# A change to a kernel

A Trainium2 kernel in raw Bass. Each change is traced through the code before it is run; then its result is given, and at the end why.

## The inputs

From the reference program:

~~~python
D_MODEL = 1024
BATCH = 1
SEQ = 512
DEPTH = 1
HEAD_DIM = 64
N_SB = 4
N_MOBA = 4
N_FOX = 4
N_DSA = 4
BRANCH_W = 4 * HEAD_DIM
N_BRANCH = 4
Q_BLOCK = 128
MOBA_BLOCK = 256
MOBA_TOPK = 3
MOBA_Q_CHUNK = 32
DSA_TOPK = 256
IDX_HEADS = 8
IDX_DIM = 32
T5_BUCKETS = 32
T5_MAX_DIST = 128
D_FF = 2816
CONV_W = 3
RMS_EPS = 1e-6
NEG_BIG = -1e30
IN_SIZES = (
    [BRANCH_W] * 3
    + [BRANCH_W] * 3
    + [BRANCH_W] * 3 + [N_FOX]
    + [BRANCH_W, HEAD_DIM, HEAD_DIM]
    + [IDX_HEADS * IDX_DIM, IDX_DIM, IDX_HEADS]
)
P_IN = int(sum(IN_SIZES))
IN_SPLITS = tuple(int(v) for v in np.cumsum(IN_SIZES)[:-1])
DEPTH_2 = 2
MIX_WIDTH = D_MODEL
N_GROUPS = 4
GROUP_WIDTH = MIX_WIDTH // N_GROUPS
EPS = 1e-6
ROPE_THETA = 10000.0
MLA_HEADS = 4
MLA_NOPE = 64
MLA_ROPE = 32
MLA_V = GROUP_WIDTH // MLA_HEADS
MLA_Q_LORA = 256
MLA_KV_LORA = 128
ATTN_BLOCK = 128
SG_HEADS = 4
SG_CHUNK = 128
SG_HALF = GROUP_WIDTH
HG_HEADS = 4
HG_KEY = 128
HG_VAL = GROUP_WIDTH // HG_HEADS
RET_QK = 64
def setup_inputs(seed=0):
    out = dict(first_inputs(seed))
    for name, value in second_inputs(seed + 1).items():
        if name != "x":
            out[name + "_2"] = value
    return out
def setup_inputs(seed=0):
    import zlib
    import numpy as np
    out = dict(_drawn_inputs(seed))
    spreads = {}
    factors = {}
    for name, (base, spread) in spreads.items():
        noise = np.random.default_rng([zlib.crc32(name.encode()), seed]).standard_normal(out[name].shape)
        drawn = base * np.exp(spread * noise) if base else spread * noise
        out[name] = __import__('jax').numpy.asarray(drawn.astype(out[name].dtype))
    for name, factor in factors.items():
        out[name] = (out[name] * factor).astype(out[name].dtype)
    return out
~~~

## The kernel

This version passes the check below. Parts that the changes do not touch are left out, as marked.

~~~python
import itertools
from contextlib import ExitStack
import numpy as np
import concourse.bass as bass
from concourse import mybir
F32 = mybir.dt.float32
F32R = mybir.dt.float32r
BF16 = mybir.dt.bfloat16
U8 = mybir.dt.uint8
I32 = mybir.dt.int32
ACT = mybir.ActivationFunctionType
ALU = mybir.AluOpType
AX = mybir.AxisListType
P = 128
S = 512
TT = S // P
D = 1024
DC = D // P
# ... lines 19 to 22 left out
LAYERS = 2
# ... lines 24 to 36 left out
A_COLS = dict(sbq=0, sbk=256, sbv=512, mbq=768, mbk=1024, mbv=1280, fxq=1536, fxk=1792, fxv=2048,
              fxf=2304, dsq=2308, dsk=2564, dsv=2628, ixq=2692, ixk=2948, ixw=2980)
B_COLS = dict(cq=0, ckv=256, zu=416, zv=672, hq=928, hf=1440, hi=1952, hg=2208,
              rq=2464, rk=2720, rv=2976, rg=3232)
SB_BEHIND = ("mbq", "mbk", "mbv", "dsq", "ix", "dsf", "fxq", "fxk")
ROUNDS = [(2 * u, 2 * u + 1) for u in range(16)] + [(32 + u,) for u in range(16)]
# ... lines 43 to 50 stand in the diff
L_ROWS = dict(ffn1=0, mix=8, q=16, kv=18, sg=19, lb=21, hg=25, ret=27, ffn2=29, ple=37)
L_NROWS = 45
BEHIND = {0: ("branch", 0, 0), 1: ("gate", 0, 1, 0), 2: ("gate", 0, 1, 1), 3: ("branch", 0, 1), 4: ("gate", 0, 2, 0),
          5: ("gate", 0, 2, 1), 6: ("branch", 0, 2), 7: ("table", 0), 8: ("gate", 0, 3, 0), 9: ("gate", 0, 3, 1),
          10: ("branch", 0, 3), 11: ("table", 1), 12: ("gate", 1, 0, 0), 13: ("gate", 1, 0, 1), 15: ("table", 2),
          16: ("gate", 1, 1, 0), 17: ("gate", 1, 1, 1), 18: ("branch", 1, 0), 19: ("table", 3), 20: ("branch", 1, 1),
          21: ("gate", 1, 2, 0), 22: ("gate", 1, 2, 1), 23: ("branch", 1, 2), 24: ("gate", 1, 3, 0),
          25: ("gate", 1, 3, 1), 26: ("branch", 1, 3), 27: ("gate", 2, 0, 0), 29: ("gate", 2, 0, 1),
          30: ("gate", 2, 1, 0), 31: ("gate", 2, 1, 1), 32: ("gate", 3, 0, 0), 33: ("gate", 3, 0, 1),
          34: ("branch", 2, 0), 35: ("branch", 2, 1), 36: ("gate", 2, 2, 0), 37: ("gate", 2, 2, 1),
          38: ("branch", 2, 2), 39: ("gate", 2, 3, 0), 40: ("gate", 2, 3, 1), 41: ("branch", 2, 3),
          43: ("gate", 3, 1, 0), 44: ("gate", 3, 1, 1), 46: ("gate", 3, 2, 0), 47: ("gate", 3, 2, 1)}
AHEAD = [("gate", 0, 0, 0), ("gate", 0, 0, 1)]
LAST = [("gate", 3, 3, 0), ("branches", 3, 0), ("gate", 3, 3, 1), ("branches", 3, 2)]
def head_block(u):
    return 2 * (u // (2 * TT)) + u % 2, u % (2 * TT) // 2
def ready(unit):
    if unit == 0:
        return ("gate", 0, 0)
# ... lines 70 to 127 left out
    key = [np.exp((P - 1 - p).astype(f32) * g) for g in lg]
# ... lines 129 to 148 left out
    def up(self, *what):
        self.n += self.unit
        if what:
            self.same(*what)
        return self.sem, self.unit
# ... lines 154 to 157 left out
    def at(self, *what):
        known = self.book.known
        if known is None:
            return self.sem, 1
        name, n = known.marks[what]
        return self.book.sems[name], n
    def last(self):
        return self.sem, self.n
def program(nc, x, out, k, scratch, book):
# ... lines 167 to 191 left out
    sb("between", [P, 40])
# ... lines 193 to 197 left out
    def C(name, rows=slice(0, P)):
# ... lines 199 to 201 left out
    def area(n, at=None):
# ... lines 203 to 221 left out
    sbq, sbk = chunks(area(1024)), chunks(area(1024))
    sbv = area(1024).rearrange("p (i d) -> p i d", i=TT)
    zlog = area(1024)
    mbq, mbk, fxq, fxk, dsq = (chunks(area(1024)) for _ in range(5))
    mbv, fxv = (area(1024).rearrange("p (i d) -> p i d", i=TT) for _ in range(2))
# ... lines 227 to 245 left out
    def operand(at, n=DC):
        return chunks(ar[:, at:at + n * S], n)
    yh, yl = operand(0), operand(4096)
    mh, ml = operand(9216), operand(13312)
# ... lines 250 to 270 left out
    outrow = area(4096, 8192).rearrange("p (i d) -> p i d", i=TT)
# ... lines 272 to 276 left out
    zu, zv = chunks(area(1024)), area(1024).rearrange("p (i d) -> p i d", i=TT)
# ... lines 278 to 280 left out
    hgate = chunks(area(1024))
# ... lines 282 to 320 left out
    bank = [ctx.enter_context(nc.psum_tensor(f"bank{i}", [P, S], F32)) for i in range(8)]
    SC, PT, OB = bank[4:6], bank[6], bank[7]
# ... lines 323 to 329 left out
    T = Engine(book, book.sems["tensor_done"], "tensor_done")
    V = Engine(book, book.sems["vector_done"], "vector_done")
    A = Engine(book, book.sems["scalar_done"], "scalar_done")
    Q = Engine(book, book.sems["stores"], "stores")
# ... lines 334 to 343 left out
    Q.unit = 16
    pair_of = {}
    out_of = {}
    done_at = {}
# ... lines 348 to 351 left out
    def _(sp):
        def load(dst, src, *what):
            sp.dma_start(dst, src).then_inc(*loads.up(*what))
        def rowload(dst, src, n):
            load(dst[0:n, :], src.rearrange("(c q) -> c q", q=P))
        def piece(*parts):
            s = load_at.n % 2
            for dst, src in parts:
                if load_at.n >= 2:
                    sp.wait_ge(split, 2 * load_at.n - 2)
                sp.dma_start(dst(raw[:, s, :]), src).then_inc(landed[s], 16)
            assert len(parts) == 2
            load_at.up()
        def whole(w, c0):
            def half(a):
# ... lines 367 to 383 left out
        def row(dst, src, n, *what):
            sp.dma_start(dst[0:n, :], src.rearrange("(c q) -> c q", q=P)).then_inc(*row_loads.up(*what))
        w = k["w_in"][0]
        sp.dma_start(const[:, 0:P], k["const"][:, 0:P]).then_inc(*first_loads.up())
        sp.dma_start(rows_a[0:8, :], k["norm_mix_g"][0].rearrange("(c q) -> c q", q=P)).then_inc(*first_loads.up("first"))
# ... lines 389 to 395 left out
        sp.dma_start(t5_in[0:32, :], k["t5_bias"]).then_inc(*row_loads.up())
        sp.dma_start(onehot[0:32, :], k["onehot"][0:32, :]).then_inc(*row_loads.up())
# ... lines 398 to 404 left out
        sp.dma_start(foxb[0:4, :], k["fox_b_f"].rearrange("a h -> h a")).then_inc(*row_loads.up("rows"))
        whole(w, A_COLS["sbk"] + P)
        sp.dma_start(const[:, P:], k["const"][:, P:]).then_inc(*const_load.up("const"))
# ... lines 408 to 424 left out
        def ffn(w_gate, w_up, w_down, between=None):
# ... lines 426 to 430 left out
            def half(g):
# ... lines 432 to 440 left out
        up = k["w_up"][0]
        ffn(up[:, 0:FF], up[:, FF:2 * FF], k["w_down"][0])
        for l in range(LAYERS):
# ... lines 444 to 448 left out
            def tables(n):
                if n == 2:
                    sp.wait_ge(*Q.at("added", "c", DC - 1))
                    load(pos_i.bitcast(I32), k["positions_2"].to_broadcast([P, S]), "pos")
                if n == 8:
                    sp.wait_ge(*Q.at("pos_in"))
# ... lines 455 to 474 left out
            slab(w, B_COLS["zv"])
            sp.wait_ge(*Q.at("gms", "h", 1, l))
            load(sgw, at_layer("sg_w_s").rearrange("(h t) s -> t h s", h=NH))
            load(sgb[0:NH, :], at_layer("sg_b_s"), "sg", l)
            for name in ("rg", "hg"):
                slab(w, B_COLS[name])
            proj("lout", at_layer("w_out"))
            def ple_input(n):
                if n == FC + 8:
                    sp.wait_ge(*Q.at("hidden", f"g{l}", FC - 1))
# ... lines 485 to 487 left out
            for j in range(4):
                slab(pg, j * 256)
                if j % 2 == 0:
# ... lines 491 to 497 stand in the diff
    @block.gpsimd
    def _(pool):
        for n in range(book.known.pieces if book.known else 4):
# ... lines 501 to 508 left out
            for q in range(4):
                c = slice(q * PIECE // 4, (q + 1) * PIECE // 4)
# ... lines 511 to 513 left out
    def _(pe):
        slabs = {}
        turn = [0]
        def slab_start(key, wide=False, ring=2, by_banks=False):
            s = (turn[0] + 1) % (3 if wide else ring)
            turn[0] = s
            out_of[key] = slabs.get(s)
            if s in slabs:
                by_banks = by_banks and slabs[s][0] in BY_BANKS
                pe.wait_ge(*T.at("evac0" if by_banks else "evac", *slabs[s]))
            slabs[s] = key
            pair_of[key] = s
            return s
# ... lines 527 to 532 left out
        def piece_used(ins, *what):
            ins.then_inc(*used.up(*what))
            used_at.up()
        def products(psum, cols, rhs, wait=True, middle=None, whole=True):
            last = len(rhs) - 1
            if wait:
                piece_split(1)
            for i, (xhi, xlo) in enumerate(rhs):
                pe.matmul(psum, cols(wh, i), xhi, start=(i == 0), stop=False)
                ins = pe.matmul(psum, cols(wh, i), xlo, start=False, stop=False)
            if whole:
                ins.then_inc(rounded_read, 1)
            if middle:
                middle()
            if wait:
                piece_split(2)
            for i, (xhi, xlo) in enumerate(rhs):
                ins = pe.matmul(psum, cols(wl, i), xhi, start=False, stop=(i == last))
            return ins
        def piece_cols(c0=0, width=P, n=P):
            p = used_at.n % 2
            return lambda w, i: w[:, p, i * width + c0:i * width + c0 + n]
        def gemm_fm(key, rhs, ready=None, order=range(DC), wide=False, late=DC):
            if ready is None:
                for b in range(2):
                    gemm_half(key, rhs, b, wide)
                return
            for _ in fm_steps(key, rhs, ready, order, wide, late):
                pass
        def fm_steps(key, rhs, ready, order, wide, late):
# ... lines 563 to 569 left out
            for at, end, b in steps:
                o = bank[2 * s + b][:, :]
                ahead = late == DC and (at, b) == (0, 1)
                if at == 0:
                    pe.wait_ge(split, 2 * used_at.n + 2 * b + (1 if ahead else 2))
                for i in order[at:end]:
# ... lines 576 to 578 left out
                    c = slice(i * P, i * P + P)
# ... lines 580 to 584 left out
                    if not ahead:
                        ins = pe.matmul(o, w_lo, xhi, start=False, stop=(i == order[-1]))
                if ahead:
                    pe.wait_ge(split, 2 * used_at.n + 2 * b + 2)
                    for i in order[at:end]:
                        ins = pe.matmul(o, wl[:, (p + b) % 2, i * P:i * P + P], rhs[i][0], start=False, stop=False)
                if end == DC:
# ... lines 592 to 599 stand in the diff
        def token_major(s, rhs, cols, both_parts=None, middle=None, pieces=2, key=None):
            last = len(rhs) - 1
            for tiles in ((0, 2), (1, 3)):
                out = {i: bank[2 * s + i // 2][:, i % 2 * 256:i % 2 * 256 + 256] for i in tiles}
                for i in tiles:
                    if i == 2 and key:
                        second_bank(key)
                    t = slice(i * P, i * P + P)
                    for j, (xhi, xlo) in enumerate(rhs):
                        pe.matmul(out[i], xhi[:, t], cols(wh, j), start=(j == 0), stop=False)
                        ins = pe.matmul(out[i], xlo[:, t], cols(wh, j), start=False, stop=False)
                if tiles[0] == 1:
# ... lines 612 to 615 left out
                for i in tiles:
                    for j, (xhi, _) in enumerate(rhs):
                        ins = pe.matmul(out[i], xhi[:, i * P:i * P + P], cols(wl, j), start=False, stop=(j == last))
                if middle and tiles[0] == 0:
                    middle()
            return ins
        def gemm_tm(key, rhs, middle=None):
# ... lines 623 to 634 left out
        def grains_fm(key, rhs, ring=2):
# ... lines 636 to 655 left out
        def grains_tm(key, rhs, ring=2):
# ... lines 657 to 686 left out
        xk, yk, mk = parts(xh, xl, DC), parts(yh, yl, DC), parts(mh, ml, DC)
        def squares(tag, psum, n=0):
            pe.wait_ge(*T.at("acc", tag, n))
            pe.matmul(psum[:, :], ones[:, 0, :], total[:, n, :], start=True, stop=True).then_inc(*T.up("ms", tag, n))
# ... lines 691 to 706 left out
        def attention(tag, score, value, between, begun, behind):
            def scores(u):
                hh, i = head_block(u)
                if u >= 2:
                    pe.wait_ge(*T.at("score_used", tag, u - 2))
                score(SC[u % 2], hh, i).then_inc(*T.up("score", tag, u))
            scores(0)
            scores(1)
            begun()
            for u in range(NH * TT):
                hh, i = head_block(u)
                pe.wait_ge(*T.at("prob", tag, u))
                if u >= 1:
                    pe.wait_ge(*T.at("probT", tag, u - 1))
                p = lprob[:, u % 2, :]
                for j in range(i + 1):
                    ins = pe.transpose(PT[:, j * P:j * P + P], p[:, j * P:j * P + P], ident)
                ins.then_inc(*T.up("turned", tag, u))
                if u + 2 < NH * TT:
                    scores(u + 2)
                between(u)
                if u % 2:
                    pe.wait_ge(*T.at("probT", tag, u))
                    pair_values(u, value, lprobT).then_inc(*T.up("pv", tag, u))
                behind(u)
# ... lines 732 to 812 left out
        def second_slab(key):
# ... lines 814 to 830 left out
            pe.wait_ge(*T.at("rows"))
# ... lines 832 to 835 left out
            pe.transpose(PT[:, 264:264 + n], rows_l[0:n, :], ident[0:n, 0:n]).then_inc(*T.up("cols_turned"))
# ... lines 837 to 846 left out
        tiles = {}
        def latent_values():
# ... lines 849 to 852 left out
            ins.then_inc(*T.up("gemm", "dst"))
        def behind(names, key, u, middle=None):
# ... lines 855 to 859 left out
            if u == 2:
                pe.wait_ge(*T.at("evac", "sbv"))
# ... lines 862 to 878 left out
        def values_around(first_scores):
            def middle():
                rank_one_first()
                pe.wait_ge(*T.at("evac", "sbk"))
# ... lines 883 to 906 left out
        def branch(key, rhs2, wide=False, middle=None):
# ... lines 908 to 913 left out
        def branches(key, j, rhs2):
            banks = []
            piece_split(1)
            for c in range(4):
# ... lines 918 to 923 left out
                psum, cols = banks[c], piece_cols(c * P, 512)
# ... lines 925 to 929 left out
            for c, psum in enumerate(banks):
# ... lines 931 to 933 left out
                if c == 1:
                    ins.then_inc(*T.up("gemm", *key, j))
            piece_used(ins, "gemm", *key, j + 1)
        def decay_table(hh):
# ... lines 938 to 940 left out
            pe.matmul(bank[2 * s][:, :], one[:, 1, hh, :], cum[0:NH, :], start=True, stop=True)\
                .then_inc(*T.up("gemm", "fxt", hh))
# ... lines 943 to 946 left out
        pe.wait_ge(*T.at("evac", "ix"))
# ... lines 948 to 980 left out
        def ffn(tag, rhs, after, far, between=lambda q, kk: None):
# ... lines 982 to 988 left out
            for q in range(4):
                s = slab_start((tag, "d", q), True)
                for kk in range(FC // 2):
# ... lines 992 to 1021 left out
                    else:
# ... lines 1023 to 1025 left out
                        second(0).then_inc(*T.up("gemm0", tag, "d", q))
# ... lines 1027 to 1036 left out
        for l in range(LAYERS):
# ... lines 1038 to 1050 left out
            def key_rotation():
                s = slab_start(("rot", 2, l))
                pe.wait_ge(*T.at("evac", "ckv", l))
                pe.matmul(bank[2 * s][:, :], C("swap32", slice(64, 96)), kpe, start=True, stop=True)\
                    .then_inc(*T.up("gemm", "rot", 2, l))
                done_at["rot", 2, l] = now[0]
                yield "end"
            def query_rotation():
# ... lines 1059 to 1062 left out
                ins.then_inc(*T.up("gemm", "rot", 0, l))
# ... lines 1064 to 1066 left out
            def latent_queries():
# ... lines 1068 to 1073 left out
                ins.then_inc(*T.up("gemm", "uq", 0, l))
# ... lines 1075 to 1083 left out
            def latent_keys():
# ... lines 1085 to 1088 left out
                ins.then_inc(*T.up("gemm", "uk", l))
# ... lines 1090 to 1109 left out
            def spatial_mix(c):
                if c == 0:
                    pe.wait_ge(*T.at("zv_normed", l))
                    pe.wait_ge(*T.at("ms_read", "r", 0, l))
# ... lines 1114 to 1153 left out
            def off_blocks(hh, part):
                if part == 0:
# ... lines 1156 to 1158 left out
                    if hh == 3:
                        pe.wait_ge(*T.at("ms_read", "h", 0, l))
# ... lines 1161 to 1169 left out
            def recurrence_out(hh):
                r = hh % 2 * HD
                where = {(1, 0): 0, (2, 1): 1, (3, 2): 2, (2, 0): 3, (3, 1): 4, (3, 0): 5}
                if hh == 0:
                    pe.wait_ge(*T.at("evac", "hi", l))
                    pe.wait_ge(*T.at("ms_read", f"kv{l}"))
# ... lines 1176 to 1187 left out
            def mean_square(tag, c, psum, src):
                pe.wait_ge(*T.at("gsq", tag, c, l))
                pe.matmul(psum[:, :], C("group"), src, start=True, stop=True).then_inc(*T.up("gms", tag, c, l))
            for n in range(UNITS):
# ... lines 1192 to 1203 left out
                if n == 6:
                    pe.wait_ge(*T.at("ms_read", f"q{l}"))
# ... lines 1206 to 1249 left out
            def ret_out(*heads_of):
                if heads_of[0] == 0:
                    pe.wait_ge(*T.at("rqd", l))
                if heads_of[0] == 2:
                    pe.wait_ge(*T.at("gout", "r", 0, l))
# ... lines 1255 to 1271 left out
            lout_first = fm_steps((f"lout{l}", 0), lout_in, f"lout{l}", LOUT_ORDER, True, 2)
            def between(u):
                now[0] = LATENT + u
                if u >= 14:
                    if u == 14:
                        turn[0] = 1
                    pe.wait_ge(*T.at("score_used", f"ml{l}", u))
# ... lines 1279 to 1310 left out
                if u == 1:
                    pe.wait_ge(*T.at("ms_read", "h", 1, l))
# ... lines 1313 to 1319 left out
            attention(f"ml{l}", score_mla, lambda hh, j: mv[j // 2][:, j % 2, hh * HD:hh * HD + HD], between,
                      recurrence_ends, behind_values)
            assert done_at["hg", l] == LATENT + 11, done_at
            proj(f"lout{l}", lout_in, LOUT_ORDER, lout_first)
            def ple_turn(q, kk):
                if (q, kk) in ((2, 5), (3, 7)):
# ... lines 1326 to 1329 left out
                    for i in range(TT):
                        ins = pe.transpose(OB[:, i * P:i * P + P], pin[:, i, c * P:c * P + P], ident)
                    ins.then_inc(*T.up("p_turned", l, c))
            ffn(f"g{l}", yk, f"f2{l}", True, ple_turn)
            def out_turn(c):
                pe.wait_ge(*T.at("scaled", c))
                if c >= 2:
                    pe.wait_ge(*T.at("out_row", c - 2))
# ... lines 1338 to 1345 stand in the diff
                if j % 2 == 0:
                    branches(("branch", f"p{l}"), j, parts(op_hi, op_lo, 2))
                if l == LAYERS - 1 and j:
# ... lines 1349 to 1367 stand in the diff
        def copy_tm(key, dst, f=ACT.Copy):
            copy_pair(key, [dst[:, 2 * b:2 * b + 2, :].rearrange("p i d -> p (i d)") for b in range(2)], f=f)
        def first_parts(tag, src, dst, ready="xn", begin=0, scale=1.0):
            for i, a in enumerate(src):
# ... lines 1372 to 1376 left out
        def normed_input(tag, after, c, gain, dst, first_gain=None):
            act.wait_ge(*A.at("added", after, c))
            act.activation(dst[:, c, :], h[:, c, :], ACT.Copy, scale=gain[:, c:c + 1]).then_inc(*A.up("xh", tag, c))
            square(tag, c)
# ... lines 1381 to 1383 left out
        def square(tag, c):
            if c >= 2:
                act.wait_ge(*A.at("summed", tag, max(c - 2, 1)))
            act.activation(sq[:, c % 2, :], h[:, c, :], ACT.Square).then_inc(*A.up("sq", tag, 0, c))
# ... lines 1388 to 1395 left out
        def root(psum, *what, log=nrm[:, 0, :], y=nrm[:, 1, :]):
            ln_exp()
            act.wait_ge(*A.at(*what))
            act.activation(log, psum, ACT.Ln, bias=eps[:, 0:1]).then_inc(*A.up())
            act.wait_ge(*A.last())
            act.activation(y, log, ACT.Exp, scale=-0.5).then_inc(*A.up("rt", *what[1:]))
# ... lines 1402 to 1408 stand in the diff
                if u >= 2:
                    act.wait_ge(*A.at("turned", tag, u - 2))
# ... lines 1411 to 1420 stand in the diff
                act.wait_ge(*A.at("turned", tag, u))
                act.activation(lprobT[:, u % 2, 0:n], PT[:, 0:n], ACT.Copy).then_inc(*A.up("probT", tag, u))
                if copy_first:
                    expo(u + 1)
                if between:
                    between(u)
                if u % (2 * TT) == 2 * TT - 1:
                    c = u // (2 * TT)
                    act.wait_ge(*A.at("pv", tag, u))
                    act.activation(cq[:, c, :], OB[:, :], ACT.Copy).then_inc(*A.up("o", tag, c))
        def attentions(tags, between):
# ... lines 1432 to 1440 left out
            for v in range(len(tags) * m):
# ... lines 1442 to 1446 left out
                act.activation(probT[:, u % 2, 0:n], PT[:, 0:n], ACT.Copy).then_inc(*A.up("probT", tag, u))
# ... lines 1448 to 1451 left out
        def out_half(tag, u, b):
# ... lines 1453 to 1458 left out
            act.activation(attn[:, c, :], OB[:, :], ACT.Copy).then_inc(*A.up("o", tag, c))
            act.wait_ge(*A.last())
            act.activation(op_hi[:, b % 2 * 2 + c, :], attn[:, c, :], ACT.Copy).then_inc(*A.up("branch_first", b, c))
        def gate_on(b, g, dst):
# ... lines 1463 to 1465 left out
            for c in range(2):
                act.activation(dst[:, c, :], bank[2 * s + c][:, :], other_table(ACT.Tanh), scale=0.5)\
                    .then_inc(*A.up("evac" if c else "evac0", "gate", b, g))
# ... lines 1469 to 1489 left out
        def stick_breaking():
# ... lines 1491 to 1503 left out
            for u in range(NH * TT):
# ... lines 1505 to 1512 left out
                act.activation(probT[:, u % 2, 0:n], PT[:, 0:n], ACT.Copy).then_inc(*A.up("probT", "sb", u))
# ... lines 1514 to 1546 left out
        act.activation(pcol[:, DC:A_NROWS], PT[:, DC:A_NROWS], ACT.Copy).then_inc(*A.up())
        act.activation(convw.rearrange("p j c -> p (j c)"), PT[:, 128:128 + 6 * FC], ACT.Copy).then_inc(*A.up())
        act.activation(lcol[:, :], PT[:, 264:264 + n], ACT.Copy).then_inc(*A.up("cols_in"))
        act.wait_ge(*A.at("t5a"))
        act.activation(t5_rev[0:8, P:P + S], OB[0:8, :], ACT.Copy).then_inc(*A.up("t5_kept"))
# ... lines 1552 to 1555 left out
        def first_values():
            act.wait_ge(*A.at("rcol_mix"))
            act.activation(rcol[:, :], OB[:, 0:TT], ACT.Copy).then_inc(*A.up("rcol_mix_in"))
            s = evac_start(("sbv",))
            act.wait_ge(*A.at("rcol_mix_in"))
            for i in range(TT):
                act.activation(sbv[:, i, :], bank[2 * s + i // 2][:, i % 2 * 256:i % 2 * 256 + 256], ACT.Copy,
                               scale=rcol[:, i:i + 1])\
                    .then_inc(*A.up(*(() if i % 2 == 0 else ("evac" if i == TT - 1 else "evac0", "sbv"))))
# ... lines 1565 to 1598 left out
        def ffn(tag, after, far, between=lambda n: None):
# ... lines 1600 to 1635 left out
        for l in range(LAYERS):
# ... lines 1637 to 1654 left out
            def head_exps(hh):
# ... lines 1656 to 1658 left out
                for i in range(TT):
                    c = slice(i * P, i * P + P)
                    act.activation(hT[:, 0, c], hS[:, hh, c], ACT.Exp, scale=-1.0, bias=hS[:, hh, i * P + P - 1:i * P + P])\
                        .then_inc(*A.up())
# ... lines 1663 to 1671 stand in the diff
            def level_copy(n):
                hh, lv = divmod(n, UNIT_LEVELS)
                act.wait_ge(*A.at("lvl", n, l))
# ... lines 1675 to 1683 left out
            def latent_in(n):
                if done_at["uq", 0, l] == n:
# ... lines 1686 to 1691 left out
                if done_at["rot", 0, l] == n:
# ... lines 1693 to 1712 left out
            act.activation(rcol[:, :], PT[:, 0:TT], ACT.Copy).then_inc(*A.up("rcol_in", l))
# ... lines 1714 to 1759 left out
            for n in range(UNITS):
# ... lines 1761 to 1773 left out
                if lv in (2, 4):
# ... lines 1775 to 1778 left out
                    act.activation(off[:, a:b], PT[:, 0:b - a], ACT.Copy).then_inc(*A.up("offs", hh, lv // 4, l))
# ... lines 1780 to 1796 left out
                if done_at["hi", l] == n - 1:
                    rows_in("hi", hi)
                if done_at["rv", l] == n - 1:
                    rows_in("rv", rv)
                latent_in(n - 1)
                if (hh, lv) == (2, 3):
                    act.wait_ge(*A.at("hg_pv", 1, l))
                    act.activation(hn[:, 0, :], OB[:, :], ACT.Copy).then_inc(*A.up("gin", "h", 0, l))
                    act.wait_ge(*A.last())
                    group_square("h", 0, gnt[:, 0, :], hn[:, 0, :])
                if (hh, lv) == (2, 6):
                    root(PT[:, :], "gms", "h", 0, l)
            latent_in(UNITS - 1)
            def begun():
                act.wait_ge(*A.at("hg_pv", 3, l))
                act.activation(hn[:, 1, :], OB[:, :], ACT.Copy).then_inc(*A.up("gin", "h", 1, l))
                act.wait_ge(*A.last())
                group_square("h", 1, gnt[:, 0, :], hn[:, 1, :])
            def gelu_or_silu(name, dst, f):
                act.wait_ge(*A.at("evac", name, l))
                for c in range(2):
                    act.activation(dst[:, c, :], dst[:, c, :], f).then_inc(*A.up(*((name, l) if c else ())))
# ... lines 1819 to 1829 stand in the diff
                        act.activation(a, a, other_table(ACT.Gelu)).then_inc(*A.up(*(("zv", l) if i else ())))
                    gelu_or_silu("zu", zu, ACT.Gelu)
                    ln_exp()
# ... lines 1833 to 1847 left out
                if u in (12, 13):
                    i = u - 10
                    act.wait_ge(*A.at("sg_out", i - 2, l))
                    lout_first(i)
# ... lines 1852 to 1855 left out
                    act.activation(sgst[:, :, 3], sgst[:, :, 1], ACT.Ln, bias=eps[:, 0:1]).then_inc(*A.up())
                    act.wait_ge(*A.last())
                    act.activation(sgst[:, :, 3], sgst[:, :, 3], ACT.Exp, scale=-0.5).then_inc(*A.up("sgroot", l))
# ... lines 1859 to 1874 stand in the diff
            for i in (4, 5):
                lout_first(i)
# ... lines 1877 to 1879 left out
            for c in range(DC):
                if c == 6:
                    act.wait_ge(*A.at("early_used", f"g{l}"))
                    for n in range(2):
                        act.wait_ge(*A.at("p_turned", l, n))
                        act.activation(op_hi[:, n, :], OB[:, :], ACT.Copy).then_inc(*A.up("p_first", l, n))
                normed_input(f"pl{l}", f"g{l}", c, lgain(l, "ple"), yh)
            root(PT[:, :], "ms", f"pl{l}", 0)
            def out_row(c):
                act.wait_ge(*A.at("out_turned", c))
                act.activation(outrow[:, :, c * P:c * P + P],
                               (PT, OB)[c % 2][:, :].rearrange("p (i d) -> p i d", i=TT), ACT.Copy)\
                    .then_inc(*A.up("out_row", c))
            def gate_half(j, c):
                tag, a = f"p{l}", sg4[:, j % 2 * 2 + c, :]
                act.wait_ge(*A.at("evac", "gate", tag, j) if c else A.at("gate_in", tag, j))
                act.activation(a, a, other_table(ACT.Sigmoid)).then_inc(*A.up("sigmoid", tag, 2 * j + c))
                if l == LAYERS - 1 and j == 3 and c:
# ... lines 1898 to 1900 left out
                if l < LAYERS - 1:
                    normed_input(f"f1{l + 1}", tag, c, lgain(l + 1, "ffn1"), xh)
                    return
# ... lines 1904 to 1912 stand in the diff
                if l == LAYERS - 1 and j in (1, 2):
                    out_row(2 * j - 2)
# ... lines 1915 to 1918 left out
        act.wait_ge(*A.at("ms", "fin"))
        act.activation(a, bank[2 * pair_of["gate", f"p{LAYERS - 1}", 3]][:, 0:TT], ACT.Ln, bias=eps[:, 0:1]).then_inc(*A.up())
        act.wait_ge(*A.last())
        act.activation(nrm[:, 1, 0:TT], a, ACT.Exp, scale=-0.5).then_inc(*A.up("rt", "fin"))
        out_row(DC - 1)
        act.wait_ge(*A.at("rstd", "fin"))
        act.wait_ge(*A.last())
        for i in (2, 3):
            act.activation(outrow[:, i, :], outrow[:, i, :], ACT.Copy, scale=nrm[:, 1, i:i + 1])\
                .then_inc(*A.up("out_ready", i))
    @block.vector
    def _(v):
        def evac_start(key):
            v.wait_ge(*V.at("gemm", *key))
            return pair_of[key]
        def last():
            v.wait_ge(*V.last())
        def tt(out, a, b, op, *what):
            v.tensor_tensor(out, a, b, op).then_inc(*V.up(*what))
        def ts(out, a, s1, s2, op0, op1, *what):
            if op1 is None:
                v.tensor_scalar(out, a, s1, None, op0).then_inc(*V.up(*what))
            else:
                v.tensor_scalar(out, a, s1, s2, op0, op1).then_inc(*V.up(*what))
# ... lines 1943 to 1955 left out
        def rstd_first(x, tag, y=nrm[:, 1, :], t=nrm[:, 2, :]):
            v.wait_ge(*V.at("rt", *tag))
            last()
            stt(t, x, EPS, y, ALU.add, ALU.mult, "ms_read", *tag)
        def rstd_last(tag, dst=None, y=nrm[:, 1, :], t=nrm[:, 2, :]):
# ... lines 1961 to 1967 left out
        def rstd(x, tag, dst=None):
# ... lines 1969 to 1974 left out
        def attention(tag, emptied, between, behind_peak):
            def peak(u):
                n = (head_block(u)[1] + 1) * P
                v.wait_ge(*V.at("score", tag, u))
                last()
                v.tensor_reduce(stat[:, u % 2, 0:1], SC[u % 2][:, 0:n], AX.X, ALU.max).then_inc(*V.up())
                last()
                ts(stat[:, u % 2, 1:2], stat[:, u % 2, 0:1], -1.0, None, ALU.mult, None, "negmax", tag, u)
            def shares(u):
                n = (head_block(u)[1] + 1) * P
                v.wait_ge(*V.at("score_used", tag, u))
                v.reciprocal(stat[:, u % 2, 3:4], stat[:, u % 2, 2:3]).then_inc(*V.up())
                last()
                ts(lprob[:, u % 2, 0:n], lprob[:, u % 2, 0:n], stat[:, u % 2, 3:4], None, ALU.mult, None,
                   "prob", tag, u)
            for u in range(NH * TT):
                if u == 0:
                    peak(0)
                    shares(0)
                emptied(u)
                if u + 1 < NH * TT:
                    peak(u + 1)
                    behind_peak(u + 1)
                    shares(u + 1)
                between(u)
# ... lines 2000 to 2051 left out
        def gate_branch(b, g, gate, tmp):
            s = evac_start(("branch", b, g))
            v.wait_ge(*V.at("evac", "gate", b, g))
# ... lines 2055 to 2067 left out
        v.memset(ones[:, 0, :], 1.0 / D).then_inc(*V.up())
# ... lines 2069 to 2150 left out
        for u in range(NH * TT):
            n = (head_block(u)[1] + 1) * P
            sp, pr, z = soft[:, u % 2, 0:n], prob[:, u % 2, 0:n], SC[u % 2][:, 0:n]
# ... lines 2154 to 2159 left out
            v.tensor_tensor_scan(pr[:, ::-1], sp[:, ::-1], sp[:, ::-1], 0.0, ALU.add, ALU.bypass).then_inc(*V.up())
# ... lines 2161 to 2277 left out
        def gated(tag, after, far, between=lambda n: None):
# ... lines 2279 to 2366 left out
        for l in range(LAYERS):
# ... lines 2368 to 2375 left out
            def rows_out(key, dst, scale=1.0):
                s = evac_start(key)
                for b in range(2):
                    stt(dst[:, b, :], bank[2 * s + b][:, :], scale, hrstd, ALU.mult, ALU.mult,
                        "evac" if b else "evac0", *key)
            def half_out(key, dst, b):
                v.wait_ge(*V.at("gemm" if b else "gemm0", *key))
                last()
                stt(dst[:, b, :], bank[2 * pair_of[key] + b][:, :], 1.0, hrstd, ALU.mult, ALU.mult,
                    "evac" if b else "evac0", *key)
# ... lines 2386 to 2537 left out
            def layer_norm(i):
                zi, st = zv[:, i, :], sgst[:, i, :]
                v.tensor_reduce(st[:, 0:1], zi, AX.X, ALU.add).then_inc(*V.up())
                last()
                ts(st[:, 0:1], st[:, 0:1], -1.0 / 256, None, ALU.mult, None)
                last()
                ts(zi, zi, st[:, 0:1], None, ALU.add, None)
# ... lines 2545 to 2548 left out
            def gated_group(c):
# ... lines 2550 to 2552 left out
                tt(rgate[:, c, :], rgate[:, c, :], gnr[1], ALU.mult, "gout", "r", c, l)
            def emptied(u):
                if u and done0_at["rg", l] == LATENT + u - 1:
                    half_out(("rg", l), rgate, 0)
                for name, dst in (("zu", zu), ("rg", rgate)):
                    if done_at[name, l] == LATENT + u - 1:
                        half_out((name, l), dst, 1)
# ... lines 2560 to 2570 stand in the diff
                    last()
                    for c in range(2):
                        tt(hgate[:, c, :], hgate[:, c, :], hn[:, c, :], ALU.mult, "gout", "h", c, l)
                if u == 15:
                    lout_rest(7)
                if u == 0:
                    rstd_first(OB[:, :], ("h", 1, l), gnt[:, 1, :], qtmp)
                if u == 0:
                    ret_rotated(0)
                    half_out(("zu", l), zu, 0)
# ... lines 2581 to 2614 left out
                if u in (6, 7):
                    v.wait_ge(*V.at("zv", l))
# ... lines 2617 to 2652 left out
            def lout_rest(i):
                src = (cq, zu, hgate, rgate)[i // 2][:, i % 2, :]
                rest(f"lout{l}", i, src, *lout_operand(i))
# ... lines 2656 to 2666 stand in the diff
            proj(f"lout{l}", f"f2{l}", g("ffn2"), yh, yl)
            gated(f"g{l}", f"f2{l}", True)
            def ple_in(q):
                if q == 3:
                    for n in range(2):
                        v.wait_ge(*V.at("p_first", l, n))
                        tt(op_lo[:, n, :], OB[:, :], op_hi[:, n, :].bitcast(F32), ALU.subtract, "p_split", l, n)
            down(f"g{l}", 0.5, f"pl{l}", g("ple"), yh, yl, 1, ple_in)
            rstd(PT[:, :], (f"pl{l}", 0))
            def gate_in(j, c):
                tag = f"p{l}"
                if c == 0:
                    v.wait_ge(*V.at("gemm0", "gate", tag, j))
                    s = pair_of["gate", tag, j]
                else:
                    s = evac_start(("gate", tag, j))
                tt(sg4[:, j % 2 * 2 + c, :], bank[2 * s + c][:, :], r, ALU.mult,
                   *(("evac", "gate", tag, j) if c else ("gate_in", tag, j)))
                if c == 0:
                    V.same("evac0", "gate", tag, j)
            def gate_half(j, c):
# ... lines 2688 to 2696 left out
                if l < LAYERS - 1:
                    normed_rest(f"f1{l + 1}", 2 * j + c, lgain(l + 1, "ffn1"), xh, xl)
                summed(f"f1{l + 1}" if l < LAYERS - 1 else "fin", 2 * j + c)
# ... lines 2700 to 2705 left out
        x, y, t = bank[2 * pair_of["gate", f"p{LAYERS - 1}", 3]][:, 0:TT], nrm[:, 1, 0:TT], nrm[:, 2, 0:TT]
        v.wait_ge(*V.at("rt", "fin"))
# ... lines 2708 to 2711 left out
        last()
        stt(t, t, -0.5, y, ALU.mult, ALU.mult)
        last()
# ... lines 2715 to 2722 stand in the diff
        "sg_ln_2", "sg_w_s_2", "sg_b_s_2", "hg_lb_logits_2", "hg_norm_2", "ret_norm_2", "w_out_2", "ffn2_norm_2",
        "ffn2_w_gate_2", "ffn2_w_up_2", "ffn2_w_down_2", "ple_norm_2", "ple_w_proj_2", "ple_w_gate_2",
        "final_norm_2"]
def build(nc, arrays, known=None):
    k = {n: nc.dram_tensor(f"in_{n}", a.shape, mybir.dt.from_np(a.dtype), kind="ExternalInput").ap()
         for n, a in arrays.items()}
    out = nc.dram_tensor("out_0", (1, S, D), F32, kind="ExternalOutput").ap()
# ... lines 2730 to 2733 left out
def kernel(**inputs):
# ... lines 2735 to 2741 left out
    uq = arrays["mla_w_uq_2"].reshape(LAYERS, -1, NH, MLA_D)
# ... lines 2743 to 2749 left out
~~~

## The check

Each version is built for the chip and then run in the instruction-level simulator with its race detector on. The run must end, and the outputs must be finite and agree with the reference within bounds. A version can fail by a data race, a semaphore race, a deadlock, NaN or inf, wrong values, a read of memory that it has not written, or a refusal by the build. The simulator fills memory that was never written with NaN and refuses most reads of bytes that still belong to an earlier tile.

## Change 1, to the kernel above

~~~diff
--- before.py
+++ after.py
@@ -43,8 +43,8 @@
 LOUT_ORDER = (6, 0, 2, 3, 7, 1, 4, 5)
 UNITS = NH * UNIT_LEVELS
 LATENT = 100
-TURNED_FIRST = 13
-BY_BANKS = ("sbq", "sbk", "sbv", "mbq", "mbk", "mbv", "fxv", "fxq", "fxk", "dsq", "ix", "gate",
+TURNED_FIRST = (1, 9, 13)
+BY_BANKS = ("uv", "sbq", "sbk", "sbv", "mbq", "mbk", "mbv", "fxv", "fxq", "fxk", "dsq", "ix", "gate",
             "hf", "hq", "cq", "hi", "rq", "rv", "rk", "zu", "zv", "rg", "hg")
 A_ROWS = dict(mix=0, ffn=8, fin1=16, fin2=24, conv_b=32)
 A_NROWS = 32 + 2 * FC
@@ -491,7 +491,12 @@
                     two_rows(pp, 0, j * 256, 512)
         book.pieces = load_at.n
         rows = out.rearrange("(i p) d -> p i d", p=P)
-        for i in range(TT):
+        half = D // 2
+        sp.wait_ge(*Q.at("out_first"))
+        sp.dma_start(rows[:, 0, 0:half], outrow[:, 0, 0:half]).then_inc(*Q.up())
+        sp.wait_ge(*Q.at("out_ready", 0))
+        sp.dma_start(rows[:, 0, half:D], outrow[:, 0, half:D]).then_inc(*Q.up("stored", 0))
+        for i in range(1, TT):
             sp.wait_ge(*Q.at("out_ready", i))
             sp.dma_start(rows[:, i, :], outrow[:, i, :]).then_inc(*Q.up("stored", i))
         sp.wait_ge(*Q.last())
@@ -592,8 +597,8 @@
                     piece_used(ins, *(("gemm", *key) if b else ("gemm0", *key)))
                 yield
         def gemm_half(key, rhs, b, wide=False, middle=None):
-            s = slab_start(key, wide, 2, not wide) if b == 0 else pair_of[key]
-            if b and not wide:
+            s = slab_start(key, wide, 2, True) if b == 0 else pair_of[key]
+            if b:
                 second_bank(key)
             ins = products(bank[2 * s + b][:, :], piece_cols(), rhs, middle=middle)
             piece_used(ins, *(("gemm", *key) if b else ("gemm0", *key)))
@@ -1338,8 +1343,17 @@
                 for i in range(TT):
                     ins = pe.transpose((PT, OB)[c % 2][:, i * P:i * P + P], scaled[:, c % 4, i * P:i * P + P], ident)
                 ins.then_inc(*T.up("out_turned", c))
+            def gate_apart(key):
+                pe.wait_ge(*T.at("rt", f"pl{l}", 0))
+                pair_of[key] = 3
+                for b, psum in enumerate((PT, OB)):
+                    ins = products(psum[:, :], piece_cols(), yk)
+                    piece_used(ins, *(("gemm", *key) if b else ("gemm0", *key)))
             for j in range(4):
-                gemm_fm(("gate", f"p{l}", j), yk, f"pl{l}" if j == 0 else None, wide=True)
+                if l < LAYERS - 1 and j == 1:
+                    gate_apart(("gate", f"p{l}", j))
+                else:
+                    gemm_fm(("gate", f"p{l}", j), yk, f"pl{l}" if j == 0 else None, wide=True)
                 if j == 0:
                     squares(f"pl{l}", PT)
                     pe.wait_ge(*T.at("p_split", l, 1))
@@ -1349,19 +1363,19 @@
                     out_turn(2 * j - 2)
                     out_turn(2 * j - 1)
         out_turn(DC - 2)
-        out_turn(DC - 1)
         fin_ms = bank[2 * pair_of["gate", f"p{LAYERS - 1}", 3]]
         pe.wait_ge(*T.at("acc", "fin", 0))
         for i in range(TT):
             ins = pe.matmul(fin_ms[:, i:i + 1], total[:, 0, i * P:i * P + P], ones[:, 0, 0:1], start=True, stop=True)
         ins.then_inc(*T.up("ms", "fin"))
+        out_turn(DC - 1)
     @block.scalar
     def _(act):
         def copy_pair(key, dst, scale=1.0, f=ACT.Copy):
             s = evac_start(key)
             for b in range(2):
                 ins = act.activation(dst[b], bank[2 * s + b][:, :], f, scale=scale)
-                ins.then_inc(*A.up(*(("evac", *key) if b == 1 else ())))
+                ins.then_inc(*A.up("evac" if b else "evac0", *key))
         def evac_start(key):
             act.wait_ge(*A.at("gemm", *key))
             return pair_of[key]
@@ -1402,7 +1416,7 @@
         hk8 = [h[:, i, :] for i in range(DC)]
         def two(a):
             return [a[:, 0, :], a[:, 1, :]]
-        def attention(tag, between, begun=None):
+        def attention(tag, between, begun, ahead):
             def expo(u):
                 n = (head_block(u)[1] + 1) * P
                 act.wait_ge(*A.at("negmax", tag, u))
@@ -1411,10 +1425,10 @@
                 act.activation(lprob[:, u % 2, 0:n], SC[u % 2][:, 0:n], ACT.Exp, bias=stat[:, u % 2, 1:2],
                                accum_out=stat[:, u % 2, 2:3]).then_inc(*A.up("score_used", tag, u))
             expo(0)
-            if begun:
-                begun()
+            begun()
             for u in range(NH * TT):
-                copy_first = u == TURNED_FIRST
+                copy_first = u in TURNED_FIRST
+                ahead(u)
                 if u + 1 < NH * TT and not copy_first:
                     expo(u + 1)
                 n = (head_block(u)[1] + 1) * P
@@ -1663,9 +1677,9 @@
                 act.activation(hT[:, 1, :], hS[:, hh, :], ACT.Exp).then_inc(*A.up())
                 ends = hS[:, hh, :].rearrange("p (n m) -> p n m", n=TT)[:, :, P - 1]
                 act.activation(dend[:, 0:TT], ends, ACT.Exp).then_inc(*A.up("head_exp", hh, l))
-            def rows_in(name, dst, f=ACT.Copy):
+            def rows_in(name, dst, f=ACT.Copy, tiles=range(TT)):
                 s = evac_start((name, l))
-                for i in range(TT):
+                for i in tiles:
                     act.activation(dst[:, i, :], bank[2 * s + i // 2][:, i % 2 * 256:i % 2 * 256 + 256], f,
                                    scale=rcol[:, i:i + 1])\
                         .then_inc(*A.up(*(() if i % 2 == 0 else ("evac", name, l) if i == TT - 1 else ("evac0", name, l))))
@@ -1819,11 +1833,14 @@
             def lout_first(i):
                 src = (cq, zu, hgate, rgate)[i // 2][:, i % 2, :]
                 act.activation(lout_operand(i)[0], src, ACT.Copy).then_inc(*A.up("xh", f"lout{l}", i))
+            def ahead(u):
+                if done_at["zv", l] == LATENT + u - 1:
+                    rows_in("zv", zv, tiles=range(2))
             def between(u):
                 if u == 0:
                     root(OB[:, :], "gms", "h", 1, l, y=gnt[:, 1, :])
                 if done_at["zv", l] == LATENT + u - 1:
-                    rows_in("zv", zv)
+                    rows_in("zv", zv, tiles=range(2, TT))
                     act.wait_ge(*A.last())
                     for i in (0, 2):
                         a = zv[:, i:i + 2, :]
@@ -1859,16 +1876,15 @@
                 if done_at["rg", l] == LATENT + u - 1:
                     gelu_or_silu("rg", rgate, other_table(ACT.Silu))
                     ln_exp()
-                if u == 14:
+                if u == 15:
                     gelu_or_silu("hg", hgate, other_table(ACT.Silu))
-                if u == 10:
+                if u == 9:
                     act.wait_ge(*A.at("gout", "r", 0, l))
                     for i in (6, 0):
                         lout_first(i)
-                if u == 15:
-                    act.wait_ge(*A.at("gout", "r", 1, l))
-                    lout_first(7)
-            attention(f"ml{l}", between, begun)
+            attention(f"ml{l}", between, begun, ahead)
+            act.wait_ge(*A.at("gout", "r", 1, l))
+            lout_first(7)
             act.wait_ge(*A.at("o", f"ml{l}", 1))
             lout_first(1)
             act.wait_ge(*A.at("gout", "h", 1, l))
@@ -1904,9 +1920,12 @@
                 act.wait_ge(*A.at("added", tag, c))
                 if c >= 4:
                     act.wait_ge(*A.at("out_turned", c - 4))
+                if c == DC - 1:
+                    square("fin", c)
                 act.activation(scaled[:, c % 4, :], h[:, c, :], ACT.Copy,
                                scale=pcol[:, A_ROWS["fin2"] + c:A_ROWS["fin2"] + c + 1]).then_inc(*A.up("scaled", c))
-                square("fin", c)
+                if c < DC - 1:
+                    square("fin", c)
             for j in range(4):
                 gate_half(j, 0)
                 gate_half(j, 1)
@@ -2560,11 +2579,8 @@
             def between(u):
                 if u == 12:
                     spatial_out(1)
-                if u == 13:
-                    lout_rest(2)
                 if u == 14:
-                    last()
-                    rows_out(("hg", l), hgate)
+                    lout_rest(3)
                     rstd(bank[3][:, :], ("r", 1, l))
                     gated_group(1)
                     v.wait_ge(*V.at("hg", l))
@@ -2656,11 +2672,14 @@
             def behind_peak(u):
                 if u == 13:
                     spatial_out(0)
-                if u == 14:
+                if u == 12:
                     for i in (6, 0):
                         lout_rest(i)
+                    half_out(("hg", l), hgate, 0)
+                if u == 14:
+                    lout_rest(2)
                 if u == 15:
-                    lout_rest(3)
+                    half_out(("hg", l), hgate, 1)
             attention(f"ml{l}", emptied, between, behind_peak)
             for i in (1, 4, 5):
                 lout_rest(i)
@@ -2715,8 +2734,9 @@
         stt(y, y, 1.5, t, ALU.mult, ALU.add, "rstd", "fin")
         last()
         v.wait_ge(*V.at("out_row", DC - 1))
-        for i in (0, 1):
-            ts(outrow[:, i, :], outrow[:, i, :], y[:, i:i + 1], None, ALU.mult, None, "out_ready", i)
+        for i, c in ((0, slice(0, D // 2)), (0, slice(D // 2, D)), (1, slice(0, D))):
+            ts(outrow[:, i, c], outrow[:, i, c], y[:, i:i + 1], None, ALU.mult, None,
+               *(("out_first",) if c.stop < D else ("out_ready", i)))
 _INS = ["x", "norm_mix_g", "norm_ffn_g", "norm_final_g", "w_in", "fox_b_f", "t5_bias", "w_gate", "w_branch", "w_out",
         "w_up", "conv_w", "conv_b", "w_down", "p_2", "positions_2", "ffn1_norm_2", "ffn1_w_gate_2", "ffn1_w_up_2",
         "ffn1_w_down_2", "mix_norm_2", "w_in_2", "mla_q_norm_2", "mla_w_uq_2", "mla_kv_norm_2", "mla_w_ukv_2",
~~~

### Trace

1. Hunks in order.
 - Constants: `TURNED_FIRST` becomes `(1, 9, 13)`; `"uv"` joins `BY_BANKS`.
 - SP: row tile 0 of `outrow` is stored in two halves, on `out_first` and `out_ready 0`.
 - `gemm_half`: wide slabs also use `by_banks` and `second_bank`.
 - PE ple: `gate_apart` puts gate j=1 of layer 0 into `PT`, `OB` (bank[6], bank[7]) with `pair_of` = 3. `out_turn(DC - 1)` moves behind the final mean square.
 - `copy_pair`: the first half now marks `evac0`.
 - ACT attention: `begun` is always called, `ahead(u)` is new, and PT is copied first at u = 1, 9, 13.
 - `rows_in` takes `tiles`; `zv` is read in two halves.
 - ACT: silu of `hg` moves from 14 to 15, `lout_first(6)` and `(0)` from 10 to 9, and `lout_first(7)` behind attention. The last square precedes the last `scaled`.
 - DVE: `lout_rest(2)`, `(3)`, `(6)`, `(0)` move; `hg` leaves by `half_out` in behind_peak(12) and (15). The final scale has three pieces.

2. Output stores. DVE scales tile 0, columns 0..511 (`out_first`), columns 512..1023 (`out_ready 0`), then tile 1 (`out_ready 1`). SP waits for each name before its store. Tiles 2 and 3 come from ACT under `out_ready`. All marks have one writer and the halves are disjoint. DVE waits for `out_row 7` first. This closes.

3. Final mean square. Can `acc fin` depend on `out_turned 7`? ACT issues `square("fin", 7)`, then `scaled 7`. `scaled` slot 3 needs `out_turned 3`, from an earlier loop trip. The PE waits for `acc fin 0`, issues `ms fin`, then transposes chunk 7. ACT waits for `ms fin`, takes the root, and only then calls `out_row(7)`. There is no cycle.

4. `evac0` names. `copy_pair` marks `evac0` after bank 2s and `evac` after bank 2s+1. A successor of `uv` overwrites bank 2s after `evac0`. `second_bank(key)` guards the other bank; its body is left out. For wide gate keys, `gate_in(j, 0)` ends with `V.same("evac0", "gate", tag, j)`, so that name exists. Keys such as `(tag, "d", q)` have first elements outside `BY_BANKS` and keep the full `evac` wait. Nothing printed breaks.

5. Copy-first trips, u = 1. ACT waits for `turned 1`. The PE needs `prob 1`, which DVE gives in iteration 0 through `shares(1)`, and `probT 0`, which ACT gave in trip 0. ACT then calls `expo(2)`, whose `negmax 2` comes from DVE's `peak(2)` in iteration 1. DVE's `shares(2)` waits for that exp. Trips 9 and 13 have the same form. No cycle appears in the printed attention waits.

6. `zv` halves. `ahead(u)` reads tiles 0 and 1 of the pair when `done_at["zv", l] == LATENT + u - 1`; `between(u)` reads tiles 2 and 3. The first call marks `evac0` at i=1, the second `evac` at i=3. GELU follows the second call behind `A.last()`. All four tiles are filled first.

7. `hg`. The assertion places its last product in PE between(11). DVE calls `half_out(..., 0)` in behind_peak(12), inside iteration 11; PE's between(11) needs no `prob 12` in the printed lines. Bank 1 is read in behind_peak(15), inside iteration 14 and before `shares(15)`. ACT's silu at 15 waits for `evac hg`. DVE's between(14) waits for `hg` after `shares(15)` has released `prob 15`. ACT can therefore reach between(15), provided PE's between(14) does not need later DVE work. The lout step boundaries inside `fm_steps` are left out.

8. `lout` operands. `lout_rest(6)` and `(0)` run in DVE iteration 11, after ACT trip 9. `lout_rest(2)` runs in iteration 13, after ACT trip 12. `lout_rest(3)` opens between(14), after ACT trip 13. ACT's `lout_first(7)` now follows its wait on `pv 15`. Would PE between(15) need operand 7 before `pv 15`? `LOUT_ORDER` puts 7 fifth, but the lines giving the step split are left out, so this stays open. The place of `gated_group(0)` against ACT trip 9 is also left out.

9. `gate_apart`, layer 0, j = 1. OB first: its last readers are ACT's `p_first` copy and DVE's `op_lo` subtraction, which marks `p_split`. The PE waits for `p_split, 0, 1` in j = 0, so OB is free. The readers afterwards use `bank[2 * s + c]` with s = 3, which is PT and OB as intended.

10. PT. In j = 0, `squares("pl0", PT)` writes the mean square. It has two readers. ACT's `root(PT[:, :], "ms", "pl0", 0)` reads it in the Ln, then its Exp marks `rt`. DVE calls `rstd(PT[:, :], ("pl0", 0))`. The `rstd` body is left out, but the printed `rstd_first` shows its first step: `v.wait_ge(*V.at("rt", *tag))`, `last()`, `stt(t, x, EPS, y, ALU.add, ALU.mult, "ms_read", *tag)`. With x = PT, that reads PT after `rt`; its own completion mark is `ms_read`.

11. What does the PE wait for? `pe.wait_ge(*T.at("rt", f"pl{l}", 0))`, then `products(psum[:, :], ...)` with psum = PT and start=True. `rt` frees both the DVE read and the PE write. It proves ACT's read over and says nothing of DVE's. Elsewhere the PE takes `ms_read` before reusing such a bank, as in `T.at("ms_read", "r", 0, l)`.

12. Does another edge order them? `piece_split` waits for the split of weight pieces, which is gpsimd work. `p_split` is issued by DVE in `down`, ahead of `rstd`. The j = 0 branches take four banks, two wide slabs of a ring of three; gate 0 holds the third. Their earlier owners are down slabs, evacuated before `rstd`. The first evacuation after DVE's PT read is `gate_in(0, 0)`, which the PE would await only on reusing gate 0's slab. Formerly j = 1 did so; now `gate_apart` bypasses `slab_start`, so that wait has gone. Part of `branches` is left out; no printed line supplies an edge.

13. Consequence. DVE reading bank 6 and TensorE writing bank 6 are unordered. The Trainium skill's PSUM page says two engines must be kept apart per bank and quadrant by a semaphore, and that a collision is an error with wrong data. The branch products may give DVE time on a usual schedule, but time is no dependency, and the check runs a race detector.

14. Weighing. The strongest finding is the PT reuse after `rt` instead of after DVE's read. The possible waits around operand 7 and `gout r 0` rest on omitted lines and rank lower. The stores, the final reorder and the half evacuations close. The forecast is a data race on PT between DVE's `rstd` read and the first matmul of `gate_apart`.

Verdict before the run: it fails with a data race (chance of passing: 24 in 100).

### Result

The version failed with a data race.

~~~text
PsumBankConflict: PSUM bank conflict (core 0): DVE READ(bank6) and the earlier PE WRITE(bank6) both use PSUM bank 6, partitions 0-31, and nothing orders them: the earlier instruction is PE instruction #8640 and engine DVE is only synchronized with PE instructions through #8614.
Prior Instruction I-16671 :  PE Matmult out=[dt.float32@bank6_set:[[512, 128], [1, 512]]] in=[dt.float32r@arena_rounded_49_set+4096:[[26920, 128], [1, 512]], dt.float32r@wh_set+1024:[[2048, 128], [1, 128]]] start_tensor_calc=False stop_tensor_calc=False tile_size=(128, 128) tile_position=(0, 0) 
Current Instruction I-28148 : DVE TensorScalarPtr wait:S[vector_done]>=1383 out=[dt.float32@nrm_set+1024:[[1536, 128], [1, 512]]] in=[dt.float32@bank6_set:[[512, 128], [1, 512]], 0.000001, dt.float32@nrm_set+512:[[1536, 128], [1, 512]]] op0=AluOpType.add reverse0=False op1=AluOpType.mult reverse1=False apply_transpose=False is_tensor_scalar_addr=False is_scalar_tensor_tensor=True is_tensor_tensor_scan=False negate_second_output=False  update:S[vector_done]++1
~~~

## Trying a fix

Steps 10 to 12 found this. Bank6 is `PT`: PE #8640 is the earlier write, from `gate_apart`; DVE's I-28148 is `rstd_first`'s `stt`, synchronized with PE only through #8614. Waiting for `ms_read` at the new writer supplies the missing edge.

~~~diff
--- before.py
+++ after.py
@@ -1345,5 +1345,5 @@
                 ins.then_inc(*T.up("out_turned", c))
             def gate_apart(key):
-                pe.wait_ge(*T.at("rt", f"pl{l}", 0))
+                pe.wait_ge(*T.at("ms_read", f"pl{l}", 0))
                 pair_of[key] = 3
                 for b, psum in enumerate((PT, OB)):
~~~

The DVE read of `PT` completes with `ms_read`, itself after `rt`, so both readers precede the first product. DVE needs nothing from gate 1 before that mark, so no cycle appears. `OB` is already covered by `p_split`. The mark's exact name likely follows `rstd_first`, though the `rstd` body is left out. Layer 0 evidently ran past its `lout` waits; layer 1 and the final stores could still hide a fault, a moderate risk. Chance of passing: 85 in 100.

The patched version passed the check.

The run confirms that `ms_read` exists under that name for this tag and orders `PT`'s last read before the first product; the try had inferred the name from `rstd_first`, with the `rstd` body left out. The patch cures the fault with just the order needed. It gives up overlap of that product with DVE's `stt` and keeps the rest of the change. The patched version was not run on a chip. No other hunk was tested alone.

## Why change 1 failed

The deciding rule stands in the message ("nothing orders them") and in the Trainium skill's PSUM page: two engines on one bank and quadrant must be semaphore-guarded. Before the change, gate j=1 took a slab through `gemm_fm` and did not write PT. A chip could be harmed (not run): overlap raises `PSUM_COLLISION` with wrong reads, and an early start=True matmul destroys the mean square.

The trace in hindsight. The forecast of a data race was right, and step 11 decided it: `rt` "says nothing of DVE's" read. Step 10 had already picked out the exact `stt` that the message prints.

Step 12 leaned on left-out lines for the slab owners and for part of `branches`; the message confirms that no edge existed. Step 8's doubts, about operand 7 and about `gated_group(0)` against ACT trip 9, also rested on left-out lines. The patched version keeps that code unchanged and passes in the simulator, so neither stops the run there. The same pass settles, for the simulator, the unseen `second_bank` body of step 4.

To carry over. When a change sends a matmul into a PSUM bank that other engines read, list every reader and see that the write is ordered after each of the reads, by the mark of a read that follows the others or by any other wait that implies it. A mark that only starts another engine's read does not prove that read over.
